# A change to a kernel

A Trainium2 kernel in Tile. Each change is traced through the code before it is run; then its result is given, and at the end why.

## The inputs

From the reference program:

~~~python
D_MODEL = 2048
BATCH = 1
SEQ = 256
DEPTH = 1
DEC_BATCH = 8
DEC_SEQ = 8
PAST_LEN = 2048
PAGE_SIZE = 128
N_MEM = 256
X_HEADS = 4
X_HEAD_DIM = D_MODEL // 16
D_XATT = X_HEADS * X_HEAD_DIM
D_CONV_A = D_MODEL
CONV_A_W = 3
EXPAND = 2
D_INNER = EXPAND * D_MODEL
SSM_HEAD_DIM = 64
SSM_HEADS = D_INNER // SSM_HEAD_DIM
SSM_GROUPS = 8
D_STATE = 128
CONV_B_W = 4
SSD_CHUNK = 128
D_XBC = D_INNER + 2 * SSM_GROUPS * D_STATE
D_FF = 4 * D_MODEL
EPS = 1e-6
SPLIT_SIZES = (D_CONV_A, D_CONV_A, D_CONV_A, D_INNER, D_XBC, SSM_HEADS, D_XATT, 3 * D_MODEL)
D_IN_PROJ = sum(SPLIT_SIZES)
kernel_name = "hybrid_conv_ssd_memxattn_step"
~~~

The reference program's inputs, by name, type and shape:

~~~text
x_prompt: float32 [1, 256, 2048]
x_sample: float32 [8, 8, 2048]
mem_prompt: float32 [1, 256, 2048]
cache_mem_k: float32 [1, 8, 256, 4, 128]
cache_mem_v: float32 [1, 8, 256, 4, 128]
state_conv_a: float32 [1, 8, 2, 2048]
state_conv_b: float32 [1, 8, 3, 6144]
state_ssm: float32 [1, 8, 64, 64, 128]
norm_mix_pre: float32 [1, 2048]
norm_mix_post: float32 [1, 2048]
norm_mlp_pre: float32 [1, 2048]
norm_mlp_post: float32 [1, 2048]
norm_mem: float32 [1, 2048]
w_in: float32 [1, 2048, 23104]
conv_a_w: float32 [1, 3, 2048]
w_out_a: float32 [1, 2048, 2048]
conv_b_w: float32 [1, 4, 6144]
conv_b_bias: float32 [1, 6144]
dt_bias: float32 [1, 64]
a_log: float32 [1, 64]
d_skip: float32 [1, 64]
ssm_norm_w: float32 [1, 4096]
w_out_b: float32 [1, 4096, 2048]
w_mem_kv: float32 [1, 2048, 1024]
w_out_x: float32 [1, 512, 2048]
w_o: float32 [1, 2048, 2048]
w_ff1: float32 [1, 2048, 8192]
w_ff2: float32 [1, 8192, 2048]
~~~

## The kernel

This version passes the check below. Parts that the changes do not touch are left out, as marked.

~~~python
import heapq
from contextlib import ExitStack
import concourse.bass as bass
import concourse.tile as tile
from concourse import mybir
from concourse.masks import make_identity
from concourse._compat import with_exitstack
F32 = mybir.dt.float32
F32R = mybir.dt.float32r
AF = mybir.ActivationFunctionType
ALU = mybir.AluOpType
AX = mybir.AxisListType
PSUM = bass.MemoryType.PSUM
DRAM = bass.MemoryType.DRAM
P = 128
D = 2048
KD = D // P
NP = 256
NB = 8
NS = 8
TS = NB * NS
T = NP + TS
GR = 8
HG = 8
NST = 128
NM = 256
XH = 4
DFF = 8192
EPS = 1e-6
C_B, C_C, C_H = 0, 2048, 4096
C_Z = 6144
C_XBC = 10240
C_DT = 16384
C_Q = 16448
C_GA, C_GB, C_GX = 16960, 19008, 21056
@with_exitstack
def kernel_body(
    ctx: ExitStack,
    tc: tile.TileContext,
    x_prompt, x_sample, mem_prompt, cache_mem_k, cache_mem_v, state_conv_a, state_conv_b,
    state_ssm, norm_mix_pre, norm_mix_post, norm_mlp_pre, norm_mlp_post, norm_mem, w_in,
    conv_a_w, w_out_a, conv_b_w, conv_b_bias, dt_bias, a_log, d_skip, ssm_norm_w, w_out_b,
    w_mem_kv, w_out_x, w_o, w_ff1, w_ff2,
    y_prompt, y_sample, new_k, new_v, new_ca_p, new_cb_p, new_ssm_p, new_ca_s, new_cb_s, new_ssm_s,
):
    nc = tc.nc
    V, S, G, TE = nc.vector, nc.scalar, nc.gpsimd, nc.tensor
    const = ctx.enter_context(tc.tile_pool(name="const", bufs=1))
    wp = ctx.enter_context(tc.tile_pool(name="wp", bufs=3))
    pa = ctx.enter_context(tc.tile_pool(name="pa", bufs=1))
    dram = ctx.enter_context(tc.tile_pool(name="dram", bufs=1, space=DRAM))
    pm = ctx.enter_context(tc.tile_pool(name="pm", bufs=4, space=PSUM))
    px = ctx.enter_context(tc.tile_pool(name="px", bufs=4, space=PSUM))
    def mm():
        return pm.tile([P, 512], F32, name="mm")
    def ax():
        return px.tile([P, 512], F32, name="ax")
    def kview(w):
        return w.rearrange("(k p) c -> p k c", p=P)
    WIN = kview(w_in[0])
    WOA, WOB, WOX, WO = kview(w_out_a[0]), kview(w_out_b[0]), kview(w_out_x[0]), kview(w_o[0])
    WF1, WF2, WKV = kview(w_ff1[0]), kview(w_ff2[0]), kview(w_mem_kv[0])
    due, clock, order = [], [0], [0]
    def later(n, f):
        order[0] += 1
        heapq.heappush(due, (clock[0] + n, order[0], f))
    def tick():
        clock[0] += 1
        while due and due[0][0] <= clock[0]:
            heapq.heappop(due)[2]()
    def flush():
        while due:
            clock[0] = max(clock[0], due[0][0])
            heapq.heappop(due)[2]()
    def wchunk(view, k0, nk, c0, cols, behind=(None, None)):
        with tc.high_priority():
            raw = wp.tile([P, nk, cols], F32, name="raw", bufs=4)
            nc.sync.dma_start(raw, view[:, k0:k0 + nk, c0:c0 + cols])
            return split_w(raw, nk, cols, behind=behind)
    def after(ins):
        return tc.issue_after(ins.ins) if ins else ExitStack()
    def split_w(raw, nk, cols, pool=wp, tag="w", behind=(None, None), on=(S, V)):
        wh = pool.tile([P, nk, cols], F32R, name=tag + "h", bufs=3)
        wl = pool.tile([P, nk, cols], F32R, name=tag + "l", bufs=3)
        with after(behind[0]):
            on[0].activation(wh, raw, AF.Copy)
        with after(behind[1]):
            split_w.low = on[1].tensor_tensor(wl, raw, wh.bitcast(F32), ALU.subtract)
        return wh, wl
    def mm3(out, wh, wl, xh, xl, first, last):
        TE.matmul(out, wh, xh, start=first, stop=False)
        TE.matmul(out, wh, xl, start=False, stop=False)
        mm3.last = TE.matmul(out, wl, xh, start=False, stop=last)
# ... lines 94 to 106 left out
    def slots(pool, ids, dt, pre="a"):
        return [pool.tile([P, 4, T], dt, name=f"{pre}{i}") for i in ids]
    def at(tiles):
        return lambda k: tiles[k // 4][:, k % 4, :]
    ident = const.tile([P, P], F32, name="ident")
    make_identity(nc, ident)
    eps = const.tile([P, 1], F32, name="eps")
    G.memset(eps, EPS)
    zeros = const.tile([P, 3], F32, name="zeros")
    G.memset(zeros, 0.0)
    ones = const.tile([P, P], F32, name="ones")
    G.memset(ones, 1.0)
    def triangle(name, strict, n=P, block=0, out=None):
        m = const.tile([n, n], F32, name=name) if out is None else out
        G.memset(m, 1.0)
        mv = m.rearrange("p (b s) -> p b s", s=8)
        if strict:
            G.affine_select(out=mv, in_=mv, pattern=[[-8, n // 8], [-1, 8]], compare_op=ALU.is_gt, fill=0.0, base=0, channel_multiplier=1)
        else:
            G.affine_select(out=mv, in_=mv, pattern=[[8, n // 8], [1, 8]], compare_op=ALU.is_ge, fill=0.0, base=0, channel_multiplier=-1)
        if block:
            same_block(mv, n // 8, 8)
        return m
    def same_block(mv, nb, inner):
        G.affine_select(out=mv, in_=mv, pattern=[[-8, nb], [0, inner]], compare_op=ALU.is_ge, fill=0.0, base=0, channel_multiplier=1)
        G.affine_select(out=mv, in_=mv, pattern=[[8, nb], [0, inner]], compare_op=ALU.is_ge, fill=0.0, base=7, channel_multiplier=-1)
    cmask = const.tile([P, 3, P], F32, name="cmask")
    tri = triangle(None, False, out=cmask[:, 0, :])
    strict = triangle("strict", True)
    def once(m):
        G.memset(m[32:64, :], 0.0)
        G.memset(m[96:128, :], 0.0)
        for k in (0, 64):
            G.tensor_copy(m[k:k + 32, k + 32:k + 64], m[k:k + 32, k:k + 32])
        return m
# ... lines 142 to 144 left out
    own8 = const.tile([P, 16], F32, name="own8")
    G.memset(own8, 1.0)
    same_block(own8.unsqueeze(2), 16, 1)
    bones = const.tile([P, NB], F32, name="bones")
    G.tensor_copy(bones[:, 0:4], own8[:, 0:4])
    G.tensor_copy(bones[:, 4:8], own8[:, 8:12])
    own4 = const.tile([P, 4], F32, name="own4")
# ... lines 152 to 156 left out
    vec = const.tile([P, 4, P], F32, name="vec")
    def vcol(t, i):
        return vec[:, t, i:i + 1]
    g_pre = lambda m: vcol(0, m)
    g_post = lambda m: vcol(0, 16 + m)
# ... lines 162 to 168 left out
    prevb = const.tile([P, 48, 24], F32, name="prevb")
    preva = const.tile([P, 16, 16], F32, name="preva")
    rbc = const.tile([P, T], F32, name="rbc")
    zb = const.tile([P, 1], F32, name="zb")
    al = const.tile([P, 1], F32, name="al")
    D9 = const.tile([64, 9], F32, name="D9")
    xT_d = dram.tile([P, 16, T], F32, name="xT_d")
    ac_d = dram.tile([64, T], F32, name="ac_d")
    DEFER = (4, 5, 6, 7)
    defer_d = dram.tile([P, len(DEFER), 4 * T], F32, name="defer_d")
    x_p, x_s = x_prompt[0], x_sample.rearrange("b s d -> (b s) d")
    def rstd(dst, src, n, act=S, dve=V):
        act.activation(dst, src, AF.Sqrt, bias=eps[0:dst.shape[0], :], scale=1.0 / n)
        dve.reciprocal(dst, dst)
    xh = slots(pa, range(0, 4), F32R)
    xl = slots(pa, range(4, 8), F32R)
    XH, XL = at(xh), at(xl)
    with tc.tile_pool(name="x0", bufs=1, reuse_waits="tile") as p0:
        HD = D // 2
        xt = [p0.tile([P, HD], F32, name=f"xt{i}") for i in range(5)]
# ... lines 189 to 194 left out
        def columns(kb, starts):
            raw = wp.tile([P, 4, 2 * P], F32, name="raw", bufs=4)
            for u, c in enumerate(starts):
                w = 2 * P // len(starts)
                q.dma_start(raw[:, :, u * w:(u + 1) * w], WIN[:, kb:kb + 4, c:c + w])
            return raw
        def pair_of(kb):
            return columns(kb, (C_XBC + 32 * P, C_XBC + 40 * P)), columns(kb, (C_XBC,))
        vr = p0.tile([P, 4, P], F32, name="vr")
        V.memset(vr[96:128, 2, :], 0.0)
        V.memset(vr[32:64, 3, :], 0.0)
        V.memset(vr[64:128, 3, :], 0.0)
        row = lambda a: a.rearrange("a (m p) -> (a m) p", p=P)
        for i, g in enumerate((norm_mix_pre, norm_mix_post, norm_mlp_pre, norm_mlp_post, norm_mem)):
            nc.scalar.dma_start(vr[16 * i:16 * i + 16, 0, :], row(g))
        nc.scalar.dma_start(vr[80:128, 0, :], row(conv_a_w[0]))
        raws = {kb: pair_of(kb) for kb in (0, 4)}
        q.dma_start(vr[0:96, 1, :], row(conv_b_w[0, 0:2]))
        q.dma_start(vr[96:128, 1, :], row(ssm_norm_w))
        q.dma_start(vr[0:96, 2, :], row(conv_b_w[0, 2:4]))
        q.dma_start(vr[0:48, 3, :], row(conv_b_bias))
        sbv = state_conv_b[0].rearrange("b k c -> (b k) c")
        runs = []
        for f0, nf, i in ((32, 10, 8), (0, 10, 9), (10, 10, 10), (20, 10, 11)):
            t = pa.tile([P, 4, T], F32, name=f"a{i}").rearrange("p a b -> p (a b)")
            q.dma_start(t[0:24, 0:nf * P], sbv[:, f0 * P:(f0 + nf) * P])
            runs.append((f0, nf, t))
        sb = p0.tile([48, D], F32, name="sb")
        q.dma_start(sb[0:24, 0:2 * P], sbv[:, 30 * P:32 * P])
        q.dma_start(sb[0:24, 2 * P:8 * P], sbv[:, 42 * P:48 * P])
        runs += [(30, 2, sb), (42, 6, sb[:, 2 * P:8 * P])]
        q.dma_start(sb[32:48, :], state_conv_a[0].rearrange("b k c -> (b k) c"))
        for u in range(2):
            q.dma_start(zb[64 * u:64 * u + 64, :], dt_bias.rearrange("o h -> h o"))
        q.dma_start(al[64:128, :], a_log.rearrange("o h -> h o"))
        q.dma_start(D9[:, 8:9], d_skip.rearrange("o h -> h o"))
        def previous(lo, hi):
            for f0, nf, t in runs[lo:hi]:
                ps = ax()
                for f in range(nf):
                    TE.transpose(ps[:, f * 24:(f + 1) * 24], t[0:24, f * P:(f + 1) * P], ident[0:24, 0:24])
                V.tensor_copy(prevb[:, f0:f0 + nf, :], ps[:, 0:24 * nf].rearrange("p (f r) -> p f r", r=24))
        def previous_a():
            ps = ax()
            for m in range(16):
                TE.transpose(ps[:, m * 16:(m + 1) * 16], sb[32:48, m * P:(m + 1) * P], ident[32:48, 32:48])
            V.tensor_copy(preva, ps[:, 0:256].rearrange("p (f r) -> p f r", r=16))
        class InOrder:
            def __init__(self, engine):
                self.engine, self.last = engine, None
            def __getattr__(self, name):
                def issue(*args, **kw):
                    with after(self.last):
                        self.last = getattr(self.engine, name)(*args, **kw)
                    return self.last
                return issue
        V0, S0 = InOrder(V), InOrder(S)
        ss = p0.tile([P, 8], F32, name="ss")
        junk = [p0.tile([P, HD], F32, name=f"junk{i}") for i in range(2)]
        xT = p0.tile([P, 16, T], F32, name="xT")
        S0.activation(ss[:, 7:8], eps, AF.Sqrt)
        V0.memset(ss[64:128, 0:1], 1.0)
        same = p0.tile([P, TS], F32, name="same")
        V0.tensor_tensor(same, ident[:, 0:TS], ident[:, TS:P], ALU.add)
        vps = ax()
        for j in range(16):
            TE.transpose(vps[:, P * (j % 4):P * (j % 4) + P], ident, ident)
        def square(i, col, c=slice(0, HD)):
            S0.activation(junk[0][:, c], xt[i][:, c], AF.Square, accum_out=ss[:, col:col + 1])
        def turned(i, m, bank):
            ps = bank()
            for u in range(4):
                TE.transpose(ps[:, u * P:(u + 1) * P], xt[i][:, (m + u) * P:(m + u + 1) * P], ident)
            return ps
        def sample_features(m):
            V0.tensor_copy(xT.rearrange("p (h m) t -> p m h t", h=2)[:, m:m + 4, :, NP:T], turned(0, m, mm).rearrange("p (u h t) -> p u h t", u=4, h=2))
        def features(i, m, copy, bank=mm):
            t, m0 = (i - 1) // 2, 8 * ((i - 1) % 2) + m
            copy(xT[:, m0:m0 + 4, t * P:t * P + P], turned(i, m, bank).rearrange("p (u c) -> p u c", c=P))
        def by_act(o, i):
            S0.activation(o, i, AF.Copy)
        rps = ax()
        def spread(i, j, n):
            dg = p0.tile([P, P], F32, name=f"dg{i}")
            V0.tensor_scalar(dg[0:n, 0:n], ident[0:n, 0:n], ss[0:n, j:j + 1], None, ALU.mult)
            TE.matmul(rps[:, i * P:i * P + n], ones[0:n, :], dg[0:n, 0:n], start=True, stop=True)
        def vectors(i, n):
            for j in range(i, i + n):
                TE.transpose(vps[:, j * P:(j + 1) * P], vr[:, j, :], ident)
            V0.tensor_copy(vec[:, i:i + n, :], vps[:, i * P:(i + n) * P].rearrange("p (a b) -> p a b", b=P))
        square(0, 6)
        for m in (0, 4):
            sample_features(m)
        square(1, 1)
        for m in (0, 4):
            features(1, m, V0.tensor_copy)
        TE.matmul(rps[0:TS, T:T + 1], same, ss[:, 6:7], start=True, stop=True)
        V0.tensor_copy(ss[0:TS, 0:1], rps[0:TS, T:T + 1])
        vectors(0, 1)
        square(2, 2)
        features(2, 0, V0.tensor_copy)
        V0.tensor_tensor(ss[:, 1:2], ss[:, 1:2], ss[:, 2:3], ALU.add)
        square(3, 3)
        rstd(ss[:, 0:2], ss[:, 0:2], D, S0, V0)
        features(2, 4, V0.tensor_copy)
        spread(2, 0, TS)
        spread(0, 1, P)
        features(3, 0, V0.tensor_copy)
        square(4, 4, slice(0, 512))
        V0.scalar_tensor_tensor(junk[1][:, 0:512], xt[4][:, 512:HD], 1.0, xt[4][:, 512:HD], ALU.mult, ALU.mult, accum_out=ss[:, 5:6])
        V0.tensor_reduce(ss[:, 2:3], ss[:, 3:6], axis=AX.X, op=ALU.add)
        rstd(ss[:, 2:3], ss[:, 2:3], D, S0, V0)
        later_1 = turned(3, 4, ax)
        features(4, 0, by_act)
        spread(1, 2, P)
        later_2 = turned(4, 4, ax)
        def rest(ps, m):
            by_act(xT[:, m:m + 4, P:2 * P], ps.rearrange("p (u c) -> p u c", c=P))
        def normed(m, between=lambda: None):
            t = p0.tile([P, T], F32, name="t", bufs=5)
            V0.scalar_tensor_tensor(t, xT[:, m, :], g_pre(m), rps[:, 0:T] if m < 8 else rbc, ALU.mult, ALU.mult)
            h, l = XH(m), XL(m)
            S0.activation(h, t, AF.Copy)
            between()
            return (G if m % 2 else V0).tensor_tensor(l, t, h.bitcast(F32), ALU.subtract)
        first = [mm() for _ in range(4)]
        for kb in range(0, 16, 4):
            r = raws.get(kb) or pair_of(kb)
            if kb:
                ws = [split_w(r[0], 4, 2 * P, on=(S0, V0)), split_w(r[1], 4, 2 * P, p0, "j", on=(S0, V0))]
                halved = [normed(kb + k) for k in range(4)]
                if kb == 4:
                    S0.activation(rbc, rps[:, 0:T], AF.Copy)
            else:
                ws = [[pool.tile([P, 4, 2 * P], F32R, name=tag + n, bufs=3) for n in "hl"] for pool, tag in ((wp, "w"), (p0, "j"))]
                halved = []
                for k in range(4):
                    for raw, (wh, wl) in zip(r, ws):
                        S0.activation(wh[:, k, :], raw[:, k, :], AF.Copy)
                    def low():
                        for raw, (wh, wl) in zip(r, ws):
                            split_w.low = V0.tensor_tensor(wl[:, k, :], raw[:, k, :], wh[:, k, :].bitcast(F32), ALU.subtract)
                    halved.append(normed(k, low))
                    if k % 2 == 0:
                        rest(*((later_1, 4), (later_2, 12))[k // 2])
            with tc.issue_after(split_w.low.ins), after(mm3.last if kb else None):
                if kb == 8:
                    vectors(1, 3)
# ... lines 343 to 346 left out
            if kb == 12:
                with tc.issue_after(halved[2].ins):
                    for m in range(0, 16, 8):
                        nc.gpsimd.dma_start(xT_d[:, m:m + 8, :], xT[:, m:m + 8, :])
            for k in range(4):
                kk = kb + k
# ... lines 353 to 357 left out
    ACC = at(acc)
    octx = ExitStack()
    op = octx.enter_context(tc.tile_pool(name="op", bufs=1, reuse_waits="tile"))
    q_d = dram.tile([P, 4, T], F32, name="q_d")
    with ExitStack() as sctx:
        sk = sctx.enter_context(tc.tile_pool(name="sk", bufs=1, reuse_waits="tile"))
        sp = sctx.enter_context(tc.tile_pool(name="ssm", bufs=1, reuse_waits="tile"))
        dtT = sk.tile([P, 3, P], F32, name="dtT")
        negA = sk.tile([P, 3, 64], F32, name="negA")
        de0 = sk.tile([P, 64], F32, name="de0")
        wst = sk.tile([P, 3, 64], F32, name="wst")
        bc = sk.tile([P, 32, 9], F32, name="bc")
        cz = sk.tile([P, 9, 32], F32, name="cz")
        G.memset(cz, 0.0)
        czf = cz.rearrange("p b x -> p (b x)")
        col = sk.tile([P, 1], F32, name="col")
        G.memset(col, 1.0)
        S.activation(col[64:128, :], al[64:128, :], AF.Exp)
        V.tensor_scalar(col[64:128, :], col[64:128, :], -1.0, None, ALU.mult)
        dtt = sp.tile([P, 4, T], F32, name="sz")
        dtu = sp.tile([P, 4, T], F32, name="y").rearrange("p a b -> p (a b)")
# ... lines 379 to 381 left out
        def dt_project():
            ps = ax()
            for kb in range(0, 16, 8):
                with tc.high_priority():
                    raw = wp.tile([P, 8, P], F32, name="raw", bufs=4)
                    for u in range(2):
                        nc.sync.dma_start(raw[:, :, 64 * u:64 * u + 64], WIN[:, kb:kb + 8, C_DT:C_DT + 64])
                    wh, wl = split_w(raw, 8, P)
                for k in range(8):
                    mm3(ps[:, 0:T], wh[:, k, :], wl[:, k, :], XH(kb + k), XL(kb + k), kb + k == 0, kb + k == 15)
            return ps
        z, e, s1, s2 = (dtt[:, i, :] for i in range(4))
        dtd, acT = dtu[:, 0:384], dtu[0:64, 384:384 + T]
        def halves(a):
            return a.rearrange("p (q u t) -> p q u t", q=2, u=2)
        def dt_softplus(dps):
            V.tensor_scalar(z, dps[:, 0:T], zb, None, ALU.add)
            V.tensor_scalar(e, z, -1.0, None, ALU.mult)
            V.tensor_tensor(e, e, z, ALU.min)
# ... lines 401 to 412 left out
        def dt_tokens():
            ps = ax()
            with after(mm3.last):
                for c in range(3):
                    TE.transpose(ps[:, c * P:(c + 1) * P], dtd[:, c * P:(c + 1) * P], ident)
            V.tensor_copy(dtT, ps[:, 0:384].rearrange("p (c h) -> p c h", h=P))
        def dt_sums():
# ... lines 420 to 426 left out
            nc.sync.dma_start(ac_d, acT)
            S.activation(D9[:, 0:8], ps[0:64, T:T + NB], AF.Exp)
            ps = ax()
            TE.matmul(ps[:, 0:64], tri, dA[0], start=True, stop=True)
# ... lines 431 to 440 left out
        def dt_spread():
            ps = ax()
            for u, R in enumerate((dtu[0:64, 704:992], dtt.rearrange("p a b -> p (a b)")[0:64, 0:288])):
                V.tensor_tensor(R.rearrange("p (j c) -> p j c", c=9), jm[:, u, :].unsqueeze(2).broadcast_to([64, 32, 9]), D9.unsqueeze(1).broadcast_to([64, 32, 9]), ALU.mult)
                TE.matmul(ps[64 * u:64 * u + 64, 0:288], ones[0:64, 0:64], R, start=True, stop=True)
            V.tensor_copy(bc, ps[:, 0:288].rearrange("p (j c) -> p j c", c=9))
# ... lines 447 to 457 left out
        def conv(ps, f, out, nb, i):
            u = sp.tile([P, 347], F32, name="u", bufs=2)
# ... lines 460 to 465 left out
            t = sp.tile([P, 344], F32, name="ct", bufs=2)
# ... lines 467 to 476 left out
        def conv_state(nb, tiles):
            n = 27 * len(tiles)
            ps = ax()
            TE.transpose(ps[0:n, 0:P], nb.rearrange("p f r -> p (f r)"), ident)
            o = sp.tile([P, P], F32, name="nbo", bufs=2)
            S.activation(o[0:n, :], ps[0:n, 0:P], AF.Copy)
            def store():
                for i, f in enumerate(tiles):
                    nc.sync.dma_start(new_cb_p[0, 0][:, f * P:(f + 1) * P], o[27 * i:27 * i + 3, :])
                    nc.sync.dma_start(cbs_view[:, f * P:(f + 1) * P], o[27 * i + 3:27 * i + 27, :])
            later(1, store)
        def xbc(g):
            s = gs[g] = {}
            nb = sp.tile([P, 2, 27], F32, name="nb2")
            for i, (name, f) in enumerate ((("B", 32 + g), ("C", 40 + g))):
                if g:
                    ps, = project(WIN, 0, 16, C_XBC + f * P, P, XH, XL)
                else:
                    ps = first["BC".index(name)]
                s[name] = sp.tile([P, 384 if name == "B" else T], F32, name="fm" + name, bufs=1 + (name == "C"))
# ... lines 497 to 500 left out
            nb = sp.tile([P, 4, 27], F32, name="nb4")
            for j in range(0, 4, 2):
                pss = project(WIN, 0, 16, C_XBC + (4 * g + j) * P, 2 * P, XH, XL) if g or j else first[2:4]
                for i in range(2):
                    o = sp.tile([P, 384], F32, name="xs", bufs=5)
# ... lines 506 to 508 left out
        def ssm_bc(g):
# ... lines 510 to 512 left out
            for c in range(3):
                TE.transpose(ps[:, c * P:(c + 1) * P], Bf[:, c * P:(c + 1) * P], ident)
            Bt = s["Bt"] = sp.tile([P, 2, P], F32, name="Bt")
            S.activation(Bt, ps[:, 0:256].rearrange("p (c n) -> p c n", n=P), AF.Copy)
            s["BE"] = []
            for k in range(2):
                Bs = sp.tile([P, P], F32R, name=f"Bs{k}")
# ... lines 520 to 524 left out
                be = sp.tile([P, 4, P], F32R, name=f"BE{k}")
# ... lines 526 to 532 left out
            s["cb"] = sp.tile([P, 384], F32, name="cb")
            s["cbs"] = sp.tile([P, TS], F32, name="cbs")
            V.tensor_tensor(s["cb"], ps[:, 0:384], cmask.rearrange("p c s -> p (c s)"), ALU.mult)
            V.tensor_tensor(s["cbs"].rearrange("p (q t) -> p q t", q=2), ps[:, 384:448].rearrange("p (q t) -> p q t", q=2), btri_t, ALU.mult)
        def perhead(a):
            return a.unsqueeze(2).broadcast_to([P, HG, 64])
        def ssm(g):
# ... lines 540 to 543 left out
            def x_tokens():
                s["xdt"] = [sp.tile([P, HG, 64], F32, name=f"xdt{c}") for c in range(3)]
                for c in range(3):
                    ps = ax()
                    for j in range(4):
                        TE.transpose(ps[:, j * P:(j + 1) * P], xs[j][:, c * P:(c + 1) * P], ident)
                    V.tensor_tensor(s["xdt"][c], ps.rearrange("p (h e) -> p h e", e=64), perhead(dtT[:, c, hs]), ALU.mult)
                s["xdf"] = [t.rearrange("p h e -> p (h e)") for t in s["xdt"]]
                s["y"] = sp.tile([P, 4, T], F32, name="y")
            def x_weighted():
                xw = sp.tile([P, HG, 64], F32, name="xw")
                G.tensor_tensor(xw, s["xdt"][2], perhead(wst[:, 2, hs]), ALU.mult)
                xw = xw.rearrange("p h e -> p (h e)")
                s["XW"] = [sp.tile([P, 512], F32R, name=f"XW{k}") for k in range(2)]
                for k in range(2):
                    high, low = slice(64 * k, 64 * k + 64), slice(64 - 64 * k, 128 - 64 * k)
                    W = s["XW"][k]
                    S.activation(W[high, :], xw[high, :], AF.Copy)
                    V.tensor_tensor(W[low, :], xw[high, :], W[high, :].bitcast(F32), ALU.subtract)
            def two_pairs(k):
                v = [{}, {}]
                w = {}
                def loads(q):
                    pj = 4 * g + 2 * k + q
                    v[q]["ab"] = sp.tile([P, 2, T], F32, name="ab", bufs=2)
                    nc.sync.dma_start(v[q]["ab"], ac_d[2 * pj:2 * pj + 2, :].unsqueeze(0).broadcast_to([P, 2, T]))
                    v[q]["st"] = sp.tile([P, NB, NST], F32, name="st", bufs=2)
                    nc.sync.dma_start(v[q]["st"], st_in[pj * P:(pj + 1) * P])
                def decays(q):
                    ab = v[q]["ab"]
                    pj = 4 * g + 2 * k + q
                    es = v[q]["es"] = sp.tile([P, 2, TS], F32, name="es", bufs=2)
# ... lines 576 to 580 left out
                    for u in range(2):
                        h = 2 * pj + u
                        E = sp.tile([P, 384], F32, name="E", bufs=4)
# ... lines 584 to 590 left out
                    if q == 0:
                        w["ae"] = sp.tile([P, 2, TS], F32, name="ae")
# ... lines 593 to 595 left out
                def p0(q):
                    h0 = v[q]["h0"] = sp.tile([P, NB, P], F32, name="h0", bufs=2)
                    for q4 in range(2):
                        ps = ax()
                        for b in range(4):
                            TE.transpose(ps[:, b * P:(b + 1) * P], v[q]["st"][:, 4 * q4 + b, :], ident)
                        S.activation(h0[:, 4 * q4:4 * q4 + 4, :], ps.rearrange("p (b e) -> p b e", e=P), AF.Copy)
                def p1():
# ... lines 604 to 622 left out
                    w["os"] = sp.tile([P, P], F32, name="os")
                    S.activation(w["os"], po[:, 0:P], AF.Copy)
                def p2():
                    y, yq = s["y"], ax()
                    TE.transpose(yq[:, 0:P], w["os"], ident)
                    for q in range(2):
                        j = 2 * k + q
                        V.scalar_tensor_tensor(y[:, j, 0:NP], xs[j][:, 0:NP], bc[:, 4 * g + j, 8:9], w["yp"][:, NP * q:NP * q + NP], ALU.mult, ALU.add)
                    yo = sp.tile([P, 2, TS], F32, name="yo")
# ... lines 632 to 639 left out
                def p3(q):
                    st = v[q]["st"]
                    j = 2 * k + q
                    pj = 4 * g + j
                    for q4 in range(2):
                        ps = ax()
                        TE.matmul(ps, s["XW"][q4][:, j * P:(j + 1) * P], s["BE"][q4], start=True, stop=True)
                        for b in range(4):
                            bb = 4 * q4 + b
                            V.scalar_tensor_tensor(st[:, bb, :], st[:, bb, :], bc[:, pj, bb:bb + 1], ps[:, b * P:(b + 1) * P], ALU.mult, ALU.add)
                    later(1, lambda: nc.sync.dma_start(st_out[pj * P:(pj + 1) * P], st))
# ... lines 651 to 658 left out
            def weigh_prompt():
                for c in range(2):
                    G.tensor_tensor(s["xdt"][c], s["xdt"][c], perhead(wst[:, c, hs]), ALU.mult)
            def prompt_state():
                ps = ax()
                for j in range(4):
                    js = slice(j * P, (j + 1) * P)
                    TE.matmul(ps[:, js], s["xdf"][0][:, js], s["Bt"][:, 0, :], start=True, stop=False)
                    TE.matmul(ps[:, js], s["xdf"][1][:, js], s["Bt"][:, 1, :], start=False, stop=True)
                hf = sp.tile([P, NB, P], F32, name="h0", bufs=2)[:, 0:4, :]
                S.activation(hf, ps.rearrange("p (j n) -> p j n", n=P), AF.Copy)
                later(1, lambda: nc.sync.dma_start(hp_out[512 * g:512 * g + 512].rearrange("(j p) n -> p j n", p=P), hf))
# ... lines 671 to 676 left out
            def defer():
                d = defer_d[:, DEFER.index(g), :]
                for c in range(2):
                    nc.sync.dma_start(d[:, 512 * c:512 * c + 512], s["xdf"][c])
                nc.sync.dma_start(d[:, 1024:1280].rearrange("p (c n) -> p c n", c=2), s["Bt"])
            later(17 + 4 * (g == 0), defer if g in DEFER else prompt_state)
        def gate(g):
            s = gs[g]
            sz = sp.tile([P, 4, T], F32, name="sz")
# ... lines 686 to 689 left out
            def product():
                y = s["y"]
                V.tensor_tensor(y, y, sz, ALU.mult)
                S.activation(sz, y, AF.Square)
                G.tensor_tensor(sz[:, 0:2, :], sz[:, 0:2, :], sz[:, 2:4, :], ALU.add)
                G.tensor_tensor(sz[:, 0, :], sz[:, 0, :], sz[:, 1, :], ALU.add)
            def norm():
                y = s["y"]
                ps = ax()
                TE.matmul(ps[:, 0:T], ones, sz[:, 0, :], start=True, stop=True)
                rg = sp.tile([P, T], F32, name="rg")
                rstd(rg, ps[:, 0:T], 512)
                s["yh"] = op.tile([P, 4, T], F32R, name="oh")
                s["yl"] = op.tile([P, 4, T], F32R, name="ol")
                for j in range(4):
                    V.scalar_tensor_tensor(y[:, j, :], y[:, j, :], g_ssm(4 * g + j), rg, ALU.mult, ALU.mult)
                S.activation(s["yh"], y, AF.Copy)
                V.tensor_tensor(s["yl"], y, s["yh"].bitcast(F32), ALU.subtract)
# ... lines 708 to 710 left out
        def outb(g):
            s = gs[g]
            for m in range(0, 16, 2):
                pss = project(WOB, 4 * g, 4, m * P, 2 * P, lambda k: s["yh"][:, k, :], lambda k: s["yl"][:, k, :])
                for i in range(2):
                    if g == 0:
                        V.tensor_copy(ACC(m + i), pss[i][:, 0:T])
                    else:
                        V.tensor_tensor(ACC(m + i), ACC(m + i), pss[i][:, 0:T], ALU.add)
        for g in range(GR):
# ... lines 721 to 725 left out
        for m in range(0, 4, 2):
            pss = project(WIN, 0, 16, C_Q + m * P, 2 * P, XH, XL)
            for i in range(2):
                t = sp.tile([P, 384], F32, name="xs", bufs=5)
# ... lines 730 to 732 left out
    with ExitStack() as actx:
        sgp = actx.enter_context(tc.tile_pool(name="sgp", bufs=1, reuse_waits="tile"))
        kvp = actx.enter_context(tc.tile_pool(name="kvp", bufs=1, reuse_waits="tile"))
        kT = kvp.tile([P, 2, 512], F32, name="kT")
        vT = kvp.tile([P, 2, 512], F32, name="vT")
        def gate_b(m0, m1):
            for m in range(m0, m1, 2):
                pss = project(WIN, 0, 16, C_GB + m * P, 2 * P, XH, XL)
                for i in range(2):
                    sg = sgp.tile([P, T], F32, name="sg", bufs=3)
                    S.activation(sg, pss[i][:, 0:T], AF.Sigmoid)
                    G.tensor_tensor(ACC(m + i), ACC(m + i), sg, ALU.mult)
        with tc.tile_pool(name="mq", bufs=1, reuse_waits="tile") as mq:
            mh = mq.tile([P, 16, NM], F32R, name="mh")
            ml = mq.tile([P, 16, NM], F32R, name="ml")
            with tc.tile_pool(name="mp", bufs=1, reuse_waits="tile") as mp:
                ms = mp.tile([P, 2, 2], F32, name="ms")
                mr = mp.tile([P, 2], F32, name="mr")
                mt = [mp.tile([P, D], F32, name=f"mt{i}") for i in range(2)]
                for i in range(2):
                    nc.sync.dma_start(mt[i], mem_prompt[0, i * P:(i + 1) * P])
                    for k in range(2):
                        mj = mp.tile([P, 1024], F32, name="mj")
# ... lines 756 to 760 left out
                def mem_tiles(k0):
                    for k in range(k0, k0 + 2):
                        ps = ax()
                        for i in range(2):
                            TE.transpose(ps[:, i * P:(i + 1) * P], mt[i][:, k * P:(k + 1) * P], ident)
                        S.activation(mh[:, k, :], ps[:, 0:NM], AF.Identity, scale=g_mem(k))
                        V.scalar_tensor_tensor(ml[:, k, :], ps[:, 0:NM], g_mem(k), mh[:, k, :].bitcast(F32), ALU.mult, ALU.subtract)
# ... lines 768 to 787 left out
        with tc.tile_pool(name="att", bufs=1, reuse_waits="tile") as ap:
            qf = ap.tile([P, 4, T], F32, name="qf")
            nc.sync.dma_start(qf, q_d)
            o = ap.tile([P, 4, T], F32, name="o")
            mx = ap.tile([P, 8], F32, name="mx")
            sm = ap.tile([P, 8], F32, name="sm")
            scale = P ** -0.5
            def softmax(sc, n, mx, sm, pr):
                V.tensor_reduce(mx, sc, axis=AX.X, op=ALU.max)
                V.tensor_scalar(mx, mx, -scale, None, ALU.mult)
                for i in range(n):
                    S.activation(pr[:, i, :], sc[:, i, :], AF.Exp, bias=mx[:, i:i + 1], scale=scale, accum_out=sm[:, i:i + 1])
                V.reciprocal(sm, sm)
                for i in range(n):
                    V.tensor_scalar(pr[:, i, :], pr[:, i, :], sm[:, i:i + 1], None, ALU.mult)
            def keys(src):
                KT = ap.tile([P, 4, NM], F32, name="KT", bufs=5)
                for h2 in range(2):
                    ps = ax()
                    for h in range(2):
                        for i in range(2):
                            hh = 2 * h2 + h
                            TE.transpose(ps[:, h * NM + i * P:h * NM + (i + 1) * P], src[:, i, hh * P:(hh + 1) * P], ident)
                    S.activation(KT[:, 2 * h2:2 * h2 + 2, :], ps.rearrange("p (h m) -> p h m", m=NM), AF.Copy)
                return KT
            w = {}
            def prompt_keys():
                w["KT"] = keys(kT)
            def prompt_scores(h2):
                w["pr"] = [ap.tile([P, 2, NM], F32, name=f"pr{i}") for i in range(2)]
                for i in range(2):
                    ps = ax()
                    for h in range(2):
                        hh = 2 * h2 + h
                        TE.matmul(ps[:, h * NM:(h + 1) * NM], qf[:, hh, i * P:(i + 1) * P], w["KT"][:, hh, :], start=True, stop=True)
                    c = slice(4 * h2 + 2 * i, 4 * h2 + 2 * i + 2)
                    softmax(ps.rearrange("p (h m) -> p h m", m=NM), 2, mx[:, c], sm[:, c], w["pr"][i])
            def prompt_probs(h2):
                w["PT"] = []
                for h in range(2):
                    ps = ax()
                    for mtile in range(2):
                        for i in range(2):
                            TE.transpose(ps[:, mtile * NM + i * P:mtile * NM + (i + 1) * P], w["pr"][i][:, h, mtile * P:(mtile + 1) * P], ident)
                    PT = ap.tile([P, 2, NM], F32, name="PT", bufs=2)
                    V.tensor_copy(PT, ps.rearrange("p (m q) -> p m q", q=NM))
                    w["PT"].append(PT)
            def prompt_out(h2):
                for h in range(2):
                    hh = 2 * h2 + h
                    ps = ax()
                    for mtile in range(2):
                        TE.matmul(ps[:, 0:NM], vT[:, mtile, hh * P:(hh + 1) * P], w["PT"][h][:, mtile, :], start=mtile == 0, stop=mtile == 1)
                    V.tensor_copy(o[:, hh, 0:NP], ps[:, 0:NM])
# ... lines 842 to 846 left out
            qm = ap.tile([P, 4, NB, 32], F32, name="qm")
# ... lines 848 to 851 left out
            def sample_load(b):
                w["kc", b] = ap.tile([P, 2, 512], F32, name="kc", bufs=5)
                nc.sync.dma_start(w["kc", b], cache_mem_k[0, b].rearrange("(i p) h d -> p i (h d)", p=P))
            def sample_keys(b):
                w["KT", b] = keys(w["kc", b])
            def sample_scores(r):
                ps = ax()
                for i in range(4):
                    for h in range(4):
                        TE.matmul(ps[32 * h:32 * h + 32, 0:NM], qm[:, h, 4 * r + i, :], w["KT", 4 * r + i][:, h, :], start=i == 0, stop=i == 3)
                w["pr", r] = ap.tile([P, 1, NM], F32, name="prs", bufs=2)
                softmax(ps[:, 0:NM].unsqueeze(1), 1, mx[:, r:r + 1], sm[:, r:r + 1], w["pr", r])
            def sample_probs(r):
                ps = ax()
                for i in range(2):
                    TE.transpose(ps[:, i * P:(i + 1) * P], w["pr", r][:, 0, i * P:(i + 1) * P], ident)
                w["PS", r] = ap.tile([P, 2, P], F32, name="PS", bufs=2)
                V.tensor_copy(w["PS", r], ps[:, 0:NM].rearrange("p (i c) -> p i c", c=P))
            def sample_vload(b):
                w["vc", b] = ap.tile([P, 2, 512], F32, name="kc", bufs=5)
                nc.sync.dma_start(w["vc", b], cache_mem_v[0, b].rearrange("(i p) h d -> p i (h d)", p=P))
            def sample_out(r):
                ps = ax()
                for k in range(4):
                    for i in range(2):
                        for h in range(4):
                            TE.matmul(ps[32 * h:32 * h + 32, k * P:(k + 1) * P], w["PS", r][:, i, 32 * h:32 * h + 32], w["vc", 4 * r + k][:, i, h * P:(h + 1) * P], start=i == 0, stop=i == 1)
                w["os", r] = ap.tile([P, 4, P], F32, name="osb")
                V.tensor_copy(w["os", r], ps.rearrange("p (k d) -> p k d", d=P))
            def sample_place(r):
                ps = ax()
                for k in range(4):
                    TE.transpose(ps[:, k * P:(k + 1) * P], w["os", r][:, k, :], ident)
                for k in range(4):
                    c = NP + 32 * r + 8 * k
                    V.tensor_copy(o[:, :, c:c + 8], ps[:, k * P:(k + 1) * P].rearrange("p (h t) -> p h t", t=32)[:, :, 8 * k:8 * k + 8])
# ... lines 888 to 896 left out
            def halves():
                w["oh"] = op.tile([P, 4, T], F32R, name="oh")
                w["ol"] = op.tile([P, 4, T], F32R, name="ol")
                S.activation(w["oh"], o, AF.Copy)
                V.tensor_tensor(w["ol"], o, w["oh"].bitcast(F32), ALU.subtract)
# ... lines 902 to 905 left out
    def gated(pool, c0, view, kt, rh, rl, done=None):
        for m in range(0, 16, 2):
            pg = project(WIN, 0, 16, c0 + m * P, 2 * P, XH, XL)
            sg = []
            for i in range(2):
                t = pool.tile([P, T], F32, name="tp", bufs=4)
# ... lines 912 to 919 left out
    with tc.tile_pool(name="lx", bufs=1, reuse_waits="tile") as lx:
        gated(lx, C_GX, WOX, 4, lambda k: oh[:, k, :], lambda k: ol[:, k, :])
    octx.close()
    pb = ctx.enter_context(tc.tile_pool(name="pb", bufs=1, reuse_waits="tile"))
    vh, vl = slots(pb, range(0, 4), F32R, "b"), slots(pb, range(4, 8), F32R, "b")
    VH, VL = at(vh), at(vl)
    cas_view = new_ca_s[0].rearrange("b k c -> (b k) c")
    with tc.tile_pool(name="ca", bufs=1, reuse_waits="tile") as cp:
        for m in range(0, 16, 2):
            pc = project(WIN, 0, 16, C_C + m * P, 2 * P, XH, XL)
            cS = []
            for i in range(2):
                c = cp.tile([P, T], F32, name="cS", bufs=2)
# ... lines 933 to 936 left out
            if m % 6 == 0:
                nb = cp.tile([P, 6, 18], F32, name="na", bufs=2)
            for i in range(2):
                f = m + i
                u = cp.tile([P, 338], F32, name="ua", bufs=2)
# ... lines 942 to 948 left out
                t = cp.tile([P, 336], F32, name="ta", bufs=2)
# ... lines 950 to 953 left out
            def state_a(nb, f0, nf):
                ps = ax()
                TE.transpose(ps[0:18 * nf, 0:P], nb[:, 0:nf, :].rearrange("p f r -> p (f r)"), ident)
                o = cp.tile([P, P], F32, name="nao", bufs=2)
                S.activation(o[0:18 * nf, :], ps[0:18 * nf, 0:P], AF.Copy)
                def store():
                    for i in range(nf):
                        c = slice((f0 + i) * P, (f0 + i + 1) * P)
                        nc.sync.dma_start(new_ca_p[0, 0][:, c], o[18 * i:18 * i + 2, :])
                        nc.sync.dma_start(cas_view[:, c], o[18 * i + 2:18 * i + 18, :])
                later(1, store)
# ... lines 965 to 967 left out
            for i in range(2):
                f = m + i
                vv = cp.tile([P, T], F32, name="vv", bufs=2)
# ... lines 971 to 975 left out
    pb2 = ctx.enter_context(tc.tile_pool(name="pb2", bufs=1, reuse_waits="tile"))
    lt = ctx.enter_context(tc.tile_pool(name="lt", bufs=1, reuse_waits="tile"))
    def tmp(name):
        return lt.tile([P, T], F32, name=name, bufs=4)
    xh2, xl2 = slots(pb2, range(8, 12), F32R, "b"), slots(pb2, range(12, 16), F32R, "b")
    MH, ML = at(xh2), at(xl2)
    def halve(f):
        halve.high = S.activation(MH(f), ACC(f), AF.Copy)
        V.tensor_tensor(ML(f), ACC(f), MH(f).bitcast(F32), ALU.subtract)
    gated(lt, C_GA, WOA, 16, VH, VL, halve)
    r = lt.tile([P, 3], F32, name="r")
# ... lines 987 to 993 left out
    sq = [lt.tile([P, 384], F32, name=f"sq{i}") for i in range(2)]
    def squares(acc_t, src, f, add=G.tensor_tensor):
        if f == 0:
            S.activation(acc_t[:, 0:T], src, AF.Square)
            return []
        t = lt.tile([P, 384], F32, name="tq", bufs=2) if f >= 14 else tmp("tp")
        squares.last = S.activation(t[:, 0:T], src, AF.Square)
        if f >= 14:
            S.activation(t[:, T:384], src[:, NP:T], AF.Square)
            return [t]
        add(acc_t[:, 0:T], acc_t[:, 0:T], t, ALU.add)
        return []
    def rms_bcast(tiles, n):
        ps = ax()
        for i, t in enumerate(tiles):
            TE.matmul(ps[:, 0:T], ones, t[:, 0:T], start=i == 0, stop=i == len(tiles) - 1)
        rstd(rbc, ps[:, 0:T], n)
    def token_sums(ps, t, end=False):
        for i in range(3):
            token_sums.last = TE.matmul(ps[:, i:i + 1], t[:, i * P:(i + 1) * P], ones[:, 0:1], start=False, stop=end and i == 2)
    def token_start(t):
        G.tensor_copy(t[:, T:384], t[:, NP:T])
        ps = ax()
        TE.matmul(ps[:, 0:3], ones, zeros, start=True, stop=False)
        token_sums(ps, t)
        return ps
    def token_rms(ps, tiles):
        for t in tiles:
            token_sums(ps, t, t is tiles[-1])
        rstd(r, ps[:, 0:3], D)
# ... lines 1024 to 1027 left out
    def held_state(i, bank=ax):
        t, ps = held[i].rearrange("p a b -> p (a b)"), bank()
        for j in range(4):
            js = slice(j * P, (j + 1) * P)
            for c in range(2):
                ins = TE.matmul(ps[:, js], t[:, 512 * c + j * P:512 * c + j * P + P], t[:, 1024 + c * P:1024 + c * P + P], start=c == 0, stop=c == 1)
        return ps, ins
    def held_store(i, ps):
        t = held[i].rearrange("p a b -> p (a b)")[:, 0:512]
        S.activation(t, ps, AF.Copy)
        g = DEFER[i]
        nc.sync.dma_start(held_out[512 * g:512 * g + 512].rearrange("(j p) n -> p j n", p=P), t.rearrange("p (j n) -> p j n", n=P))
# ... lines 1040 to 1049 left out
    with tc.high_priority(), after(mm3.last):
# ... lines 1051 to 1054 left out
        with after(filled):
            for i, n in ((0, P), (1, P), (2, TS)):
                dg = lt.tile([P, P], F32, name=f"dg{i}")
# ... lines 1058 to 1068 left out
    HH, HL = at(hh), at(hl)
# ... lines 1070 to 1083 left out
    def flat(t):
        return t.rearrange("p a b -> p (a b)")
    def transposed(key, src, bank=ax):
        i, n4 = key
        ps = bank()
        if i < 2:
            for j in range(4):
                transposed.last = TE.transpose(ps[:, j * P:(j + 1) * P], src[n4][:, j, i * P:i * P + P], ident)
            return ps
        for j in range(4):
            TE.transpose(ps[:, j * P:(j + 1) * P], src[n4 + 1][:, j, T - P:T], ident)
        for j in range(4):
            transposed.last = TE.transpose(ps[0:TS, j * P:(j + 1) * P], src[n4][:, j, NP:T], ident)
        return ps
    def tokens_of(dst, key, src):
        S.activation(dst[key], transposed(key, src), AF.Copy)
    def place(dst, pool, pre, first, keys):
        for j in range(0, len(keys), 2):
            t = flat(pool.tile([P, 4, T], F32, name=f"{pre}{first + j // 2}"))
            for u, key in enumerate(keys[j:j + 2]):
                dst[key] = t[:, 512 * u:512 * u + 512]
    ff = slots(pa, range(8, 12), F32)
    FF = at(ff)
    for blk in range(4):
        rh, rl = slots(pb2, range(8, 12), F32R, "b"), slots(pb2, range(12, 16), F32R, "b")
        RH, RL = at(rh), at(rl)
        def evacuate(m, pss):
            for i, p_ in enumerate(pss):
                t = tmp("tp")
                V.scalar_tensor_tensor(t, p_[:, 0:T], 0.0, rbc, ALU.max, ALU.mult)
                S.activation(t, t, AF.Square)
                S.activation(RH(m + i), t, AF.Copy)
                V.tensor_tensor(RL(m + i), t, RH(m + i).bitcast(F32), ALU.subtract)
# ... lines 1117 to 1184 left out
_INS = ['x_prompt', 'x_sample', 'mem_prompt', 'cache_mem_k', 'cache_mem_v', 'state_conv_a', 'state_conv_b',
# ... lines 1186 to 1188 left out
_OUTS = [(1, 256, 2048), (8, 8, 2048), (1, 1, 256, 4, 128), (1, 1, 256, 4, 128), (1, 1, 2, 2048), (1, 1, 3, 6144),
         (1, 1, 64, 64, 128), (1, 8, 2, 2048), (1, 8, 3, 6144), (1, 8, 64, 64, 128)]
def kernel(**inputs):
# ... lines 1192 to 1198 left out
    for name in _INS:
        a = _np.ascontiguousarray(inputs[name])
        arrays[f"in_{name}_dram"] = a
        args.append(nc.dram_tensor(f"in_{name}_dram", a.shape, _mybir.dt.from_np(a.dtype), kind="ExternalInput").ap())
    for i, shape in enumerate(_OUTS):
        args.append(nc.dram_tensor(f"out_{i}_dram", shape, F32, kind="ExternalOutput").ap())
# ... lines 1205 to 1209 left out
~~~

## The check

Each version is built for the chip and then run in the instruction-level simulator with its race detector on. The run must end, and the outputs must be finite and agree with the reference within bounds. A version can fail by a data race, a semaphore race, a deadlock, NaN or inf, wrong values, a read of memory that it has not written, or a refusal by the build. The simulator fills memory that was never written with NaN and refuses most reads of bytes that still belong to an earlier tile. Tile gives a tile its slot at its first write; tiles of one tag take their slots in the order in which the code first writes them, while other ready work may be reordered; a deadlock over slots is found when the kernel is built. The race detector takes semaphore waits and drains, with what follows from them, as order. Queue order serves between TensorE's matmuls and transposes, except in the row-tile case below; on another engine it does not order a compute instruction's write after an earlier compute instruction's read, whatever the distance. It also counts as data races, when nothing orders them, two engines on one PSUM bank and 32-partition quadrant, reads included; two matmuls from different row tiles of one tiling mode into one bank and quadrant; and two Pool instructions in which different Q7 cores both read or both write the same 16 partitions, the cores being counted from each operand's start partition. A wait on an engine's compute instruction covers its earlier compute instructions. Most reads of SBUF or PSUM bytes last written under another tensor's name are refused, padding included.

## Change 1, to the kernel above

~~~diff
--- before.py
+++ after.py
@@ -206,28 +206,28 @@
         V.memset(vr[64:128, 3, :], 0.0)
         row = lambda a: a.rearrange("a (m p) -> (a m) p", p=P)
         for i, g in enumerate((norm_mix_pre, norm_mix_post, norm_mlp_pre, norm_mlp_post, norm_mem)):
-            nc.scalar.dma_start(vr[16 * i:16 * i + 16, 0, :], row(g))
-        nc.scalar.dma_start(vr[80:128, 0, :], row(conv_a_w[0]))
+            nc.gpsimd.dma_start(vr[16 * i:16 * i + 16, 0, :], row(g))
+        nc.gpsimd.dma_start(vr[80:128, 0, :], row(conv_a_w[0]))
         raws = {kb: pair_of(kb) for kb in (0, 4)}
-        q.dma_start(vr[0:96, 1, :], row(conv_b_w[0, 0:2]))
-        q.dma_start(vr[96:128, 1, :], row(ssm_norm_w))
-        q.dma_start(vr[0:96, 2, :], row(conv_b_w[0, 2:4]))
-        q.dma_start(vr[0:48, 3, :], row(conv_b_bias))
+        nc.gpsimd.dma_start(vr[0:96, 1, :], row(conv_b_w[0, 0:2]))
+        nc.gpsimd.dma_start(vr[96:128, 1, :], row(ssm_norm_w))
+        nc.gpsimd.dma_start(vr[0:96, 2, :], row(conv_b_w[0, 2:4]))
+        nc.gpsimd.dma_start(vr[0:48, 3, :], row(conv_b_bias))
         sbv = state_conv_b[0].rearrange("b k c -> (b k) c")
         runs = []
         for f0, nf, i in ((32, 10, 8), (0, 10, 9), (10, 10, 10), (20, 10, 11)):
             t = pa.tile([P, 4, T], F32, name=f"a{i}").rearrange("p a b -> p (a b)")
-            q.dma_start(t[0:24, 0:nf * P], sbv[:, f0 * P:(f0 + nf) * P])
+            nc.gpsimd.dma_start(t[0:24, 0:nf * P], sbv[:, f0 * P:(f0 + nf) * P])
             runs.append((f0, nf, t))
         sb = p0.tile([48, D], F32, name="sb")
-        q.dma_start(sb[0:24, 0:2 * P], sbv[:, 30 * P:32 * P])
-        q.dma_start(sb[0:24, 2 * P:8 * P], sbv[:, 42 * P:48 * P])
+        nc.gpsimd.dma_start(sb[0:24, 0:2 * P], sbv[:, 30 * P:32 * P])
+        nc.gpsimd.dma_start(sb[0:24, 2 * P:8 * P], sbv[:, 42 * P:48 * P])
         runs += [(30, 2, sb), (42, 6, sb[:, 2 * P:8 * P])]
-        q.dma_start(sb[32:48, :], state_conv_a[0].rearrange("b k c -> (b k) c"))
+        nc.gpsimd.dma_start(sb[32:48, :], state_conv_a[0].rearrange("b k c -> (b k) c"))
         for u in range(2):
-            q.dma_start(zb[64 * u:64 * u + 64, :], dt_bias.rearrange("o h -> h o"))
-        q.dma_start(al[64:128, :], a_log.rearrange("o h -> h o"))
-        q.dma_start(D9[:, 8:9], d_skip.rearrange("o h -> h o"))
+            nc.gpsimd.dma_start(zb[64 * u:64 * u + 64, :], dt_bias.rearrange("o h -> h o"))
+        nc.gpsimd.dma_start(al[64:128, :], a_log.rearrange("o h -> h o"))
+        nc.gpsimd.dma_start(D9[:, 8:9], d_skip.rearrange("o h -> h o"))
         def previous(lo, hi):
             for f0, nf, t in runs[lo:hi]:
                 ps = ax()
@@ -252,13 +252,15 @@
         ss = p0.tile([P, 8], F32, name="ss")
         junk = [p0.tile([P, HD], F32, name=f"junk{i}") for i in range(2)]
         xT = p0.tile([P, 16, T], F32, name="xT")
-        S0.activation(ss[:, 7:8], eps, AF.Sqrt)
-        V0.memset(ss[64:128, 0:1], 1.0)
+        S0.activation(ss[:, 7:8], ss[:, 7:8], AF.Sqrt)
+        V0.memset(ss, 1.0)
         same = p0.tile([P, TS], F32, name="same")
         V0.tensor_tensor(same, ident[:, 0:TS], ident[:, TS:P], ALU.add)
         vps = ax()
-        for j in range(16):
-            TE.transpose(vps[:, P * (j % 4):P * (j % 4) + P], ident, ident)
+        def turning(n):
+            for j in range(n):
+                TE.transpose(vps[:, P * (j % 4):P * (j % 4) + P], ident, ident)
+        turning(16)
         def square(i, col, c=slice(0, HD)):
             S0.activation(junk[0][:, c], xt[i][:, c], AF.Square, accum_out=ss[:, col:col + 1])
         def turned(i, m, bank):
@@ -290,7 +292,6 @@
             features(1, m, V0.tensor_copy)
         TE.matmul(rps[0:TS, T:T + 1], same, ss[:, 6:7], start=True, stop=True)
         V0.tensor_copy(ss[0:TS, 0:1], rps[0:TS, T:T + 1])
-        vectors(0, 1)
         square(2, 2)
         features(2, 0, V0.tensor_copy)
         V0.tensor_tensor(ss[:, 1:2], ss[:, 1:2], ss[:, 2:3], ALU.add)
@@ -299,6 +300,8 @@
         features(2, 4, V0.tensor_copy)
         spread(2, 0, TS)
         spread(0, 1, P)
+        vectors(0, 1)
+        turning(16)
         features(3, 0, V0.tensor_copy)
         square(4, 4, slice(0, 512))
         V0.scalar_tensor_tensor(junk[1][:, 0:512], xt[4][:, 512:HD], 1.0, xt[4][:, 512:HD], ALU.mult, ALU.mult, accum_out=ss[:, 5:6])
@@ -307,6 +310,7 @@
         later_1 = turned(3, 4, ax)
         features(4, 0, by_act)
         spread(1, 2, P)
+        turning(8)
         later_2 = turned(4, 4, ax)
         def rest(ps, m):
             by_act(xT[:, m:m + 4, P:2 * P], ps.rearrange("p (u c) -> p u c", c=P))
~~~

### Trace

1. The diff, hunk by hunk.
 - Hunk 1: the loads of `vr`, of the four `pa` tiles `a8` to `a11`, of `sb`, `zb`, `al` and `D9[:, 8:9]` move from `nc.scalar` or `q` to `nc.gpsimd`. Shapes and destinations stay.
 - Hunk 2: `S0.activation(ss[:, 7:8], eps, AF.Sqrt)` takes `ss[:, 7:8]` as its input. `V0.memset(ss[64:128, 0:1], 1.0)` becomes `V0.memset(ss, 1.0)`. The 16 transposes of `ident` into `vps` become `turning(16)`.
 - Hunk 3: `vectors(0, 1)` is removed after the copy into `ss[0:TS, 0:1]`.
 - Hunk 4: `vectors(0, 1)` and `turning(16)` are placed after `spread(0, 1, P)`.
 - Hunk 5: `turning(8)` is placed between `spread(1, 2, P)` and `later_2`. It writes the PSUM bank of `vps`.

2. Hunk 1, legality. Each moved DMA goes from a DRAM view to SBUF, with F32 tiles on the SBUF side. Are these operands allowed on the Pool queue? The Trainium skill, in its page "DMA: Bandwidth & Descriptors", ties transposing DMAs to the hardware path, and lets plain copies start from GpSimd. None of these carries `transpose=True`; `dt_bias.rearrange("o h -> h o")` is only a DRAM-side pattern giving `[64, 1]`. The kernel already issues `nc.gpsimd.dma_start(xT_d[:, m:m + 8, :], ...)`. The operands are legal.

3. Hunk 1, bytes of `vr`. Row 0 gets 16-partition pieces at 0, 16, 32, 48, 64, then `vr[80:128, 0, :]`: 80 + 48 = 128, complete. Row 1 gets 0:96 and 96:128. Row 2 gets 0:96, with 96:128 from `V.memset(vr[96:128, 2, :], 0.0)`. Row 3 gets 0:48, and the memsets cover 32:64 and 64:128. Partitions 32:48 of row 3 are written twice, by the memset and then by the DMA of `conv_b_bias`. Could these two collide now that the DMA is issued from Pool? They access the same tile in program order, so Tile records a write after write and emits the semaphore wait on whichever queue issues the DMA. The move changes the waiting sequencer, not the dependency.

4. Hunk 1, readers. `previous` transposes `t[0:24, ...]`, `previous_a` transposes `sb[32:48, ...]`, and `S.activation(col[64:128, :], al[64:128, :], AF.Exp)` reads `al`. Each has its writer under the same name, and each wait is on a DMA completion that Tile generates. The Pool instructions ahead of the DMAs, such as `make_identity` and the `affine_select` calls, do not wait on these loads, so no cycle arises here.

5. Hunk 2, the `ss` tile. `ss = p0.tile([P, 8], F32, name="ss")` is created just above. The next lines run in this order:
 `S0.activation(ss[:, 7:8], ss[:, 7:8], AF.Sqrt)`
 `V0.memset(ss, 1.0)`
 Which instruction writes `ss[:, 7:8]` before the activation reads it? The helpers `previous`, `previous_a` and `InOrder` lie above and none names `ss`; the tile does not exist earlier. The `tile()` call itself writes nothing. So the activation is both the first reader and the first writer of the 128 × 4 bytes of column 7.

6. Can the schedule put the memset first and save the read? The memset writes column 7, which the activation reads and writes. In trace order the activation is earlier, so Tile makes the memset follow the activation (write after read, and write after write). `S0` and `V0` are separate `InOrder` chains; neither holds the activation behind the memset. The dependency runs the wrong way on every schedule, so the activation always reads column 7 unwritten.

7. What do those bytes hold? Before the change the input was `eps`, filled by `G.memset(eps, EPS)`. Now the input is SBUF that has no write under the name `ss`. `p0` is the pool opened after `const`, `wp` and `pa`, and no pool printed above it has been closed, so the bytes are most likely never written at all and the simulator holds NaN there. Were they some earlier tile's bytes, the read would be refused for that instead. Either way it is a read of memory that this version has not written.

8. Does the value spread? The memset afterwards sets all eight columns to 1.0, and no printed line reads column 7 again: the later reads are columns 0 to 6. So wrong outputs would not follow from it; the purpose appears to be an early load of the Sqrt table. The fault is the read itself, not its result. A NaN check on the activation's output could also be the message, which makes E the neighbouring reading.

9. The wider memset. Columns 1 to 6 get 1.0 and are then overwritten: `square(0, 6)`, `square(1, 1)` and onwards use `accum_out`. Is a 1.0 added into the sums? The page "ScalarE activation tables" describes summing along the free dimension into the engine's accumulator, not into the destination's old contents. The `tensor_reduce` over `ss[:, 3:6]` reads columns 3, 4 and 5, each written by a square or by the `scalar_tensor_tensor`. Column 0 keeps 1.0 in partitions 64:128, as `rstd(ss[:, 0:2], ...)` requires, and 0:64 come from `rps`. The squares write overlapping bytes after the memset, which Tile orders across the two engines.

10. Hunks 3 and 4. `vectors(0, 1)` transposes `vr[:, 0, :]` into `vps[:, 0:128]` and copies to `vec[:, 0:1, :]`. Its first user is `g_pre(m)` in `normed`, which is called in the `kb` loop, still after the new place. `turning(16)` then overwrites columns 0 to 511 of `vps` after the V0 copy read 0 to 127. Is that PE write ordered behind the DVE read? It is the same tile and bank, and Tile tracks the write after read with a semaphore, so the bank collision does not occur. `vec` already holds its copy. At `kb == 8`, `vectors(1, 3)` writes columns 128 to 511 again before its copy reads them.

11. Hunk 5 and the slots of `ax`. `px` has `bufs=4`; `vps`, `rps`, `later_1`, `later_2` make four. `turning` allocates nothing, so first writes still come in the order `vps`, `rps`, `later_1`, `later_2`. `turning(8)` writes the `vps` bank while `later_1` awaits `rest`; the banks are different. Source and destination are `ident` and `vps`, and both operands are legal as in the first sixteen. No slot cycle appears from these lines.

12. Weighing. The moved DMAs, the moved `vectors(0, 1)` and the added transposes all close. The fault that remains is `S0.activation(ss[:, 7:8], ss[:, 7:8], AF.Sqrt)`, which reads column 7 of a new tile ahead of its first write, on every schedule and near the start of the run. The forecast is a refusal for a read of memory never written, with a NaN report as the lesser possibility.

Verdict before the run: it reads memory that it has not written, or goes out of bounds (chance of passing: 4 in 100).

### Result

The version read memory that it had not written, or went out of bounds.

~~~text
RuntimeError: Attempt to read data for sbuf tensor ss_192 (id: 47) accessed memory that's uninitialized
~~~

## Trying a fix

Steps 5 to 7 of the trace found this fault: the message's `ss_192` is the tile `ss`, and the uninitialized bytes are column 7, which the Sqrt activation reads ahead of `V0.memset(ss, 1.0)`. The repair puts that memset first, so the activation keeps its new operand and reads 1.0.

~~~diff
--- before.py
+++ after.py
@@ -253,6 +253,6 @@
         junk = [p0.tile([P, HD], F32, name=f"junk{i}") for i in range(2)]
         xT = p0.tile([P, 16, T], F32, name="xT")
+        V0.memset(ss, 1.0)
         S0.activation(ss[:, 7:8], ss[:, 7:8], AF.Sqrt)
-        V0.memset(ss, 1.0)
         same = p0.tile([P, TS], F32, name="same")
         V0.tensor_tensor(same, ident[:, 0:TS], ident[:, TS:P], ALU.add)
~~~

With the memset first in program order, Tile makes the activation wait for it, and column 7 holds 1.0 when it is read. No tile is added and no slot order changes; the two chains `S0` and `V0` gain one forward edge, so no cycle arises. The remaining risk is a second fault hidden behind this early stop, in the moved DMAs or the added transposes of `ident` into `vps`. Both traced clean, so a pass is likely. Chance of passing: 85 in 100.

The patched version passed the check.

The run confirms that the memset placed first closes the fault, and that the whole of change 1 then passes the check; the patched version was not run on a chip. It is a cure: the activation reads a defined 1.0. No part of the change is lost; the Sqrt activation now waits for the memset on the Vector engine, one order it needs. The other hunks passed together, and none was tested alone.

## Why change 1 failed

The rule that decides the case is that an activation's F32 read of SBUF bytes never written is refused; it comes from the check. Before the change the warm-up activation read `eps`, filled by `G.memset(eps, EPS)`, so it needed no write of `ss`. On a chip the failing version's activation would take whatever SBUF held, but the memset overwrites its result and no printed line reads column 7 later, so by the printed code only the checker objects (not run on a chip).

The trace in hindsight. Steps 5 and 6 decided it, and both hold. Step 7 left open never-written bytes against another tile's bytes, and step 8 left open a NaN report; the message settles on uninitialized. The patched version keeps the DMA moves to `nc.gpsimd`, the wide memset, the new place of `vectors(0, 1)` and both added `turning` calls, so what steps 2 to 4 and 9 to 11 conclude about them agrees with the run in the simulator, for all of them together. The table-load purpose in step 8 is a guess.

To carry over. When a change redirects an instruction's input to a freshly made tile, look for a write of those exact bytes earlier in the code; a memset placed after the read is held behind it and cannot help.
